# A change to a kernel

A Trainium2 kernel in raw Bass. Each change is traced through the code before it is run; then its result is given, and at the end why.

## The inputs

From the reference program:

~~~python
D_MODEL = 1024
BATCH = 1
SEQ = 512
DEPTH = 2
N_MEM = 256
EPS = 1e-6
POOL_WINDOWS = (2, 4, 8, 16)
POOL_MAX_W = max(POOL_WINDOWS)
POOL_GROUPS = len(POOL_WINDOWS)
POOL_WIDTH = D_MODEL // 2
POOL_GROUP_DIM = POOL_WIDTH // POOL_GROUPS
SGU_WIDTH = D_MODEL // 2
SGU_GROUPS = 4
SGU_GROUP_DIM = SGU_WIDTH // SGU_GROUPS
SGU_CHUNK = 128
EVEN_IN = POOL_WIDTH + 2 * SGU_WIDTH
DIL_HEADS = 8
DIL_HEAD_DIM = 64
DIL_WIDTH = DIL_HEADS * DIL_HEAD_DIM
DIL_PAIRS = ((128, 1), (512, 4), (2048, 16))
DIL_BLOCK = 128
ROPE_THETA = 500000.0
ROPE_DIM = DIL_HEAD_DIM // 4
RET_HEADS = 4
RET_HEAD_DIM = 128
RET_WIDTH = RET_HEADS * RET_HEAD_DIM
RET_CHUNK = 128
RET_THETA = 10000.0
ODD_SIZES = (DIL_WIDTH, DIL_WIDTH, DIL_WIDTH, RET_WIDTH, RET_WIDTH, RET_WIDTH, RET_WIDTH)
ODD_IN = sum(ODD_SIZES)
XATTN_HEADS = 4
XATTN_HEAD_DIM = D_MODEL // XATTN_HEADS
D_FF = -(-8 * D_MODEL // (3 * 256)) * 256
N_EVEN = (DEPTH + 1) // 2
N_ODD = DEPTH // 2
_drawn_inputs = setup_inputs
def setup_inputs(seed: int = 0) -> dict:
    key = jax.random.key(seed)
    ks = iter(jax.random.split(key, 32))
    f32 = jnp.float32
    def normal(shape, fan_in):
        return jax.random.normal(next(ks), shape, f32) * (fan_in ** -0.5)
    def gain(shape):
        return 1.0 + 0.02 * jax.random.normal(next(ks), shape, f32)
    return {
        "x": jax.random.normal(next(ks), (BATCH, SEQ, D_MODEL), f32),
        "mem": jax.random.normal(next(ks), (BATCH, N_MEM, D_MODEL), f32),
        "even_mix_norm": gain((N_EVEN, D_MODEL)),
        "even_w_in": normal((N_EVEN, D_MODEL, EVEN_IN), D_MODEL),
        "pool_w": normal((N_EVEN, POOL_GROUPS, POOL_GROUP_DIM, POOL_GROUP_DIM), POOL_GROUP_DIM),
        "pool_scale": gain((N_EVEN, POOL_WIDTH)),
        "sgu_norm": gain((N_EVEN, SGU_WIDTH)),
        "sgu_w": normal((N_EVEN, SGU_GROUPS, SGU_CHUNK, SGU_CHUNK), SGU_CHUNK),
        "sgu_b": gain((N_EVEN, SGU_GROUPS, SGU_CHUNK)),
        "even_w_out": normal((N_EVEN, POOL_WIDTH + SGU_WIDTH, D_MODEL), POOL_WIDTH + SGU_WIDTH),
        "odd_mix_norm": gain((N_ODD, D_MODEL)),
        "odd_w_in": normal((N_ODD, D_MODEL, ODD_IN), D_MODEL),
        "odd_w_out": normal((N_ODD, DIL_WIDTH + RET_WIDTH, D_MODEL), DIL_WIDTH + RET_WIDTH),
        "xattn_norm": gain((DEPTH, D_MODEL)),
        "mem_norm": gain((DEPTH, D_MODEL)),
        "xattn_wq": normal((DEPTH, D_MODEL, D_MODEL), D_MODEL),
        "xattn_wkv": normal((DEPTH, D_MODEL, 2 * D_MODEL), D_MODEL),
        "xattn_wo": normal((DEPTH, D_MODEL, D_MODEL), D_MODEL),
        "ffn_norm": gain((DEPTH, D_MODEL)),
        "ffn_w_gate_up": normal((DEPTH, D_MODEL, 2 * D_FF), D_MODEL),
        "ffn_w_down": normal((DEPTH, D_FF, D_MODEL), D_FF),
        "final_norm": gain((D_MODEL,)),
    }
def setup_inputs(seed=0):
    import zlib
    import numpy as np
    out = dict(_drawn_inputs(seed))
    spreads = {}
    factors = {'even_mix_norm': 3.057,
     'pool_scale': 4.463,
     'sgu_norm': 8.0,
     'sgu_b': 6.559,
     'odd_mix_norm': 4.555,
     'xattn_norm': 8.0,
     'mem_norm': 8.0,
     'ffn_norm': 3.24,
     'final_norm': 2.754}
    for name, (base, spread) in spreads.items():
        noise = np.random.default_rng([zlib.crc32(name.encode()), seed]).standard_normal(out[name].shape)
        drawn = base * np.exp(spread * noise) if base else spread * noise
        out[name] = __import__('jax').numpy.asarray(drawn.astype(out[name].dtype))
    for name, factor in factors.items():
        out[name] = (out[name] * factor).astype(out[name].dtype)
    return out
~~~

## The kernel

This version passes the check below. Parts that the changes do not touch are left out, as marked.

~~~python
from contextlib import ExitStack
import numpy as np
import concourse.bass as bass
from concourse import mybir
F32 = mybir.dt.float32
F32R = mybir.dt.float32r
ACT = mybir.ActivationFunctionType
ALU = mybir.AluOpType
AX = mybir.AxisListType
P = 128
D = 1024
S = 512
M = 256
KT = D // P
TT = S // P
MT = M // P
DFF = 2816
FT = DFF // P
# ... lines 19 to 25 left out
DIL_H, RET_H, X_H = 8, 4, 4
DH = 64
NEG = -1e30
U_V, U_A, U_OUT0, U_MIX0 = 0, 4, 12, 20
U_DV, U_DQK, U_RV, U_RQK, U_RG, U_OUT1, U_MIX1 = 0, 4, 12, 16, 24, 28, 36
# ... lines 31 to 38 left out
A_V, A_A, A_U, A_POOL, A_SGU, A_OUT0, A_MIX0 = 0, 4, 8, 12, 16, 20, 28
B_V, B_QK, B_RV, B_D, B_R, B_OUT1, B_MIX1 = 0, 4, 12, 16, 32, 36, 44
A_K, A_XV, A_KV = 0, 8, 12
A_Q, A_XO, A_O, A_X = 0, 8, 16, 24
# ... lines 43 to 47 left out
C_EVEN, C_ODD, C_XN, C_FN, C_MN, C_PS, C_ALL = 0, 8, 16, 32, 48, 64, 68
def aux_plan():
    who, at = [], {}
    def add(name, s):
        at[name] = len(who)
        who.extend(s)
    add("mem", "vvvv")
    add("mem row", "v")
    add("x", "a" * 8)
    add(("row", 0), "v")
    for layer in range(LAYERS):
        if layer:
            add(("mean", 3), "v")
# ... lines 61 to 69 left out
        add(("mean", 3 * layer + 1), "v")
        add(("row", 3 * layer + 1), "v")
        add(("xs", layer, 0), "aa")
        add(("xs", layer, 1), "aa")
        order_x(lambda h: add(("xs", layer, h), "aa"), lambda h: add(("xt", layer, h), "aa"), lambda h: None)
        add(("mean", 3 * layer + 2), "v")
        add(("row", 3 * layer + 2), "v")
    add("out", "v" * 8)
# ... lines 78 to 87 stand in the diff
        if h + 1 < RET_H:
            scores(h + 1)
        values(h)
        if h:
            turn(h - 1)
    turn(RET_H - 1)
def side_units(h):
# ... lines 95 to 100 left out
def program(nc, d):
    who, aux_at = aux_plan()
    with ExitStack() as ctx:
        def sem(name):
            return ctx.enter_context(nc.semaphore(name))
        def fixed(name, shape, dt=F32):
            return ctx.enter_context(nc.sbuf_tensor(name, shape, dt))
        base = (nc.sbuf_base + 31) // 32 * 32
        fixed("arena", [P, 120 * 256])
        def at(name, kib, shape, dt=F32):
            return nc.alloc_sbuf_tensor_at(name, shape, dt, offset=int(base + kib * 1024))
# ... lines 112 to 115 left out
        x_tok = at("x_tok", 0, [P, TT, D])
        mem_tok = at("mem_tok", 16, [P, MT, D])
# ... lines 118 to 122 left out
        pool_w = at("pool_w", 74.5, [P, 4, P])
        sgu_b = at("sgu_b", 76.5, [P, 4, P])
        sgu_g = at("sgu_g", 78.5, [P, S])
        junk = at("junk", 84, [P, D])
        mem_hi = at("mem_hi", 32, [P, KT, M], F32R)
        mem_lo = at("mem_lo", 40, [P, KT, M], F32R)
        xk = at("xk", 48, [P, KT, M])
# ... lines 130 to 136 stand in the diff
        cs_r = at("cs_r", 32, [P, 2, S])
        decay012 = at("decay012", 32, [P, 3, S])
        band = at("band", 38, [P, S])
        tv_d = at("tv_d", 40, [P, TT, S])
        tq = at("tq", 48, [P, 8, S])
        tv = at("tv", 64, [P, TT, S])
        cs_d = at("cs_d", 72, [P, 2, S])
# ... lines 144 to 148 left out
        y_tok = at("y_tok", 88, [P, TT, D])
# ... lines 150 to 167 left out
        ssq_m = fixed("ssq_m", [P, MT])
        ssq_v = fixed("ssq_v", [P, TT])
        var_e = fixed("var_e", [P, TT])
        var_m = fixed("var_m", [P, MT])
        var_v = fixed("var_v", [P, TT])
        rstd_tok = fixed("rstd_tok", [P, TT])
        rstd_m = fixed("rstd_m", [P, MT])
# ... lines 175 to 183 left out
        auxs = [ctx.enter_context(nc.psum_tensor(f"aux{i}", [P, 512], F32)) for i in range(4)]
        raw_in = [sem(f"raw_in{i}") for i in range(RING)]
        hi_ready = sem("hi_ready")
        lo_ready = sem("lo_ready")
        unit_used = sem("unit_used")
        acc_done = sem("acc_done")
        acc_drained = sem("acc_drained")
# ... lines 191 to 198 stand in the diff
        fin_in = sem("fin_in")
        const_set = sem("const_set")
        ws_masked = sem("ws_masked")
        x_sq = sem("x_sq")
        sq_ready = sem("sq_ready")
        sq_added = sem("sq_added")
        uhi_ready = sem("uhi_ready")
        u_ready = sem("u_ready")
        var_ready = sem("var_ready")
        rstd_ready = sem("rstd_ready")
# ... lines 209 to 226 left out
        dve_step = sem("dve_step")
        max_ready = sem("max_ready")
        exp_ready = sem("exp_ready")
        p_ready = sem("p_ready")
        pt_ready = sem("pt_ready")
        in_ready = sem("in_ready")
        rvar_ready = sem("rvar_ready")
# ... lines 234 to 240 stand in the diff
        def aux_free(eng, t):
            if t >= 4:
                w = who[t - 4]
                eng.wait_ge(aux_free_v if w == "v" else aux_free_a, who[:t - 3].count(w))
        def slot_free(eng, n, i=None):
            ends, count = used[n]
            eng.wait_ge(acc_done if ends else unit_used, lin(count, i, RING))
        PHX, PHM1 = (8, 24), 16
        XMAX, DMAX = (0, 2 * X_H + TT * DIL_H), 2 * X_H
        SILU = (0, FT + RET_H)
        ROUND = {0: 1, 1: 3, 2: 4, 3: 5, 4: 6, 5: 7, 6: 8}
        def freed_v(t):
            return who[:t + 1].count("v")
# ... lines 254 to 267 left out
        def kv_used(a):
            rows_used(a + A_K, KT)
            cols_used(a + A_XV, MT)
            cols_used(a + A_XV + MT, MT)
        for layer in range(LAYERS):
            a = MIX_ACC[layer]
            if layer == 0:
# ... lines 275 to 277 left out
                rows_used(a + A_OUT0, KT)
            else:
# ... lines 280 to 283 left out
                    for r in side_units(h):
                        if r is not None:
                            used.append((True, a + B_D + r[1] + 1))
                rows_used(a + B_OUT1, KT)
                kv_used(KV_ACC[1])
            rows_used(X_ACC[layer] + A_Q, KT)
            rows_used(X_ACC[layer] + A_O, KT)
# ... lines 291 to 300 stand in the diff
                    sp.wait_ge(lo_ready, i * RING + (j - RING + 1))
# ... lines 302 to 308 stand in the diff
        def _(act):
            def split(n, i=None):
                if n >= UNITS:
                    return
                s = n % RING
                act.wait_ge(raw_in[s], lin(16 * (n // RING + 1), i, 16))
                if n >= RING:
                    slot_free(act, n - RING, i)
                act.activation(w_hi[:, s, :], raw[:, s, :], ACT.Copy).then_inc(hi_ready, 1)
            def residual(norm, j, gcol, t):
                act.wait_ge(acc_drained, t + 1)
# ... lines 320 to 323 left out
                if gcol is not None:
                    act.activation(u_hi[:, j, :], hT[:, j, :], ACT.Copy, scale=vecs[:, gcol + j:gcol + j + 1])\
                        .then_inc(uhi_ready, 1)
            def mem_hi_part(layer, j):
                act.wait_ge(aux_free_v, freed_v(aux_at["mem"] + j // 2))
                act.activation(mem_hi[:, j, :], memT[:, j, :], ACT.Copy,
                               scale=vecs[:, C_MN + 8 * layer + j:C_MN + 8 * layer + j + 1]).then_inc(mhi_ready, 1)
# ... lines 331 to 338 stand in the diff
            act.dma_start(sgu_b[:, :, :], d["sgu_b"].rearrange("p (g t) -> p g t", g=4)).then_inc(c0_in, 16)
# ... lines 340 to 346 stand in the diff
            for n in range(1, LEAD):
                split(n)
            for t in range(MT):
                if t:
                    act.wait_ge(x_sq, t)
                act.activation(junk[:, :], mem_tok[:, t, :], ACT.Square, accum_out=ssq_m[:, t:t + 1]).then_inc(x_sq, 1)
            for j in range(KT):
                split(j + LEAD)
                if 2 <= j < 2 + TT:
                    act.wait_ge(x_in, 16 * TT)
                    act.wait_ge(x_sq, MT + j - 2)
                    act.activation(junk[:, :], x_tok[:, j - 2, :], ACT.Square, accum_out=ssq[:, j - 2:j - 1])\
                        .then_inc(x_sq, 1)
            for j in range(KT):
                split(KT + j + LEAD)
                t = aux_at["x"] + j
                act.wait_ge(aux_done, t + 1)
                act.activation(hT[:, j, :], auxs[t % 4][:, :], ACT.Copy).then_inc(aux_free_a, 1)
                act.wait_ge(aux_free_a, freed_a(t))
                act.activation(u_hi[:, j, :], hT[:, j, :], ACT.Copy, scale=vecs[:, C_EVEN + j:C_EVEN + j + 1])\
# ... lines 367 to 370 left out
            for t in range(TT):
                act.wait_ge(acc_drained, a0 + A_V + t + 1)
                act.activation(vn[:, t, :], vn[:, t, :], ACT.Gelu_apprx_tanh).then_inc(vgelu, 1)
                act.wait_ge(vgelu, t + 1)
                if t == 0:
                    act.wait_ge(x_sq, TT + MT)
# ... lines 377 to 380 left out
            for g in range(4):
                split(u0 + g + 8 + LEAD)
                act.wait_ge(acc_drained, a0 + A_U + g + 1)
                act.activation(uu[:, g, :], uu[:, g, :], ACT.Gelu_apprx_tanh).then_inc(ugelu, 1)
            for g in range(4):
                act.wait_ge(acc_done, a0 + A_POOL + g + 1)
                y_hi_part(g, accs[(a0 + A_POOL + g) % 4][:, :], scale=vecs[:, C_PS + g:C_PS + g + 1])
            for g in range(4):
                act.wait_ge(y_full, g + 1)
                y_hi_part(4 + g, tmp[:, g % 2, :])
            def out_phase(layer, norm, u0, a0, gcol, with_mem=False):
# ... lines 392 to 399 stand in the diff
                    for q in range(TT):
                        act.wait_ge(max_ready, XMAX[layer] + 2 * h + q // 2 + 1)
                        t = aux_at["xs", layer, h] + q // 2
                        ins = act.activation(xp[:, h % 2, q, :], auxs[t % 4][:, (q % 2) * M:(q % 2 + 1) * M], ACT.Exp,
                                             bias=nmax[:, h % 2, q:q + 1], accum_out=psums[:, h % 2, q:q + 1])
                        if q % 2:
                            ins.then_inc(aux_free_a, 1)
                def turned(h):
# ... lines 408 to 414 stand in the diff
                        act.wait_ge(acc_done, t + 1)
                        y_hi_part(2 * h + e, accs[t % 4][:, :])
                for j in range(KT):
# ... lines 418 to 427 stand in the diff
                u0, a0 = F_UNIT[layer], F_ACC[layer]
                pr0 = layer * FT
                if layer == LAYERS - 1:
                    act.dma_start(fin_g, d["final_g"]).then_inc(fin_in, 16)
                def group(g, i=None):
                    for e in range(2):
                        pair = 2 * g + e
# ... lines 435 to 438 left out
                        if g or e:
                            idx = pair - 1 if i is None else i * 2 + (pair - 1)
                            act.activation(act_hi[:, idx, :], tmp[:, 2 + (pair - 1) % 2, :], ACT.Copy).then_inc(ahi_ready, 1)
                        if not g and not e:
                            split(n + 1 + LEAD)
                        act.wait_ge(acc_drained, lin(a0 + 2 * pair + 1, i, 4))
# ... lines 445 to 452 left out
                act.activation(act_hi[:, FT - 1, :], tmp[:, 3, :], ACT.Copy).then_inc(ahi_ready, 1)
# ... lines 454 to 458 left out
            def odd_mixer():
# ... lines 460 to 464 left out
                def partners(r, t, far):
                    act.wait_ge(acc_drained, t + 1)
                    if r >= 2:
                        act.wait_ge(rot_ready, r - 1)
                    for q in range(0, P, far):
                        o = q + far if q // far % 2 == 0 else q - far
                        ins = act.activation(tmp[q:q + far, 2 + r % 2, :], tmp[o:o + far, r % 2, :], ACT.Copy)
# ... lines 472 to 479 left out
                def turned(h):
                    for e, (o, w) in enumerate(((0, 512), (512, 512), (1024, 256))):
                        t = aux_at["dt", h] + e
                        act.wait_ge(aux_done, t + 1)
                        act.activation(dpt[:, o:o + w], auxs[t % 4][:, 0:w], ACT.Copy).then_inc(aux_free_a, 1)
                def side(place):
# ... lines 486 to 489 left out
                    else:
                        act.wait_ge(acc_drained, a0 + B_D + c + 1)
# ... lines 492 to 501 left out
                for h in range(DIL_H):
                    turned(h)
# ... lines 504 to 517 left out
                for h in range(RET_H):
                    act.wait_ge(aux_free_v, freed_v(aux_at["rt", h]))
                    y_hi_part(4 + h, tmp[:, 2 + h % 2, :])
            out_phase(0, 1, MIX_UNIT[0] + U_OUT0, MIX_ACC[0] + A_OUT0, C_XN)
            cross_attention(0)
            ffn(0)
            odd_mixer()
            out_phase(1, 4, MIX_UNIT[1] + U_OUT1, MIX_ACC[1] + B_OUT1, C_XN + 8, with_mem=True)
            for n in range(U_KV):
# ... lines 527 to 532 stand in the diff
            pool.memset(mean_w[:, :], 1.0 / D).then_inc(const_set, 1)
            pool.memset(mexp[:, :], -0.5).then_inc(const_set, 1)
            pool.memset(a_pad[:, :, 0:PAD], 0.0).then_inc(const_set, 1)
            pool.wait_ge(const_set, 4)
            def power(dst, src, n):
                pool.tensor_tensor(dst, src, mexp[:, 0:n], ALU.pow).then_inc(rstd_ready, 1)
            def norm_power(norm):
                pool.wait_ge(aux_free_v, freed_v(aux_at["mean", norm]))
                power(rstd_tok[:, :], var_e[:, :], TT)
# ... lines 542 to 549 left out
            power(rstd_m[:, :], var_m[:, :], MT)
            pool.wait_ge(var_ready, 2)
            power(rstd_tok[:, :], var_e[:, :], TT)
# ... lines 553 to 556 left out
            for g, win in enumerate(WINDOWS):
                pool.wait_ge(acc_drained, MIX_ACC[0] + A_A + g + 1)
# ... lines 559 to 598 left out
        def _(dve):
# ... lines 600 to 618 left out
            def y_lo_part(j, src, count, ready, scale=None):
                dve.wait_ge(part_hi, count)
                if scale is None:
                    ins = dve.tensor_tensor(y_lo[:, j, :], src, y_hi[:, j, :].bitcast(F32), ALU.subtract)
                else:
                    ins = dve.scalar_tensor_tensor(out=y_lo[:, j, :], in0=src, scalar=scale,
                                                   in1=y_hi[:, j, :].bitcast(F32), op0=ALU.mult, op1=ALU.subtract)
                ins.then_inc(ready, 1)
            def mean_to_var(norm):
                t = aux_at["mean", norm]
                dve.wait_ge(aux_done, t + 1)
                dve.tensor_scalar(var_e[:, :], auxs[t % 4][:, 0:TT], EPS, None, ALU.add).then_inc(aux_free_v, 1)
            def make_diag(norm):
                dve.wait_ge(rstd_ready, ROUND[norm] + 1)
                for t in range(TT):
                    ins = dve.tensor_scalar(diag[:, t * P:(t + 1) * P], ident[:, :], rstd_tok[:, t:t + 1], None,
                                            ALU.mult)
                ins.then_inc(diag_ready, 1)
            def make_row(norm):
                t = aux_at["row", norm]
                dve.wait_ge(aux_done, t + 1)
                dve.tensor_copy(rstd_row[:, :], auxs[t % 4][:, :]).then_inc(aux_free_v, 1)
                dve.wait_ge(aux_free_v, freed_v(t))
            def scaled(t, dst, sems=None, f=None):
# ... lines 643 to 648 left out
                ins.then_inc(acc_drained, 1)
            def scaled_tok(t, dst, i):
                dve.wait_ge(acc_done, t + 1)
                dve.tensor_scalar(dst, acc(t)[:, :], rstd_tok[:, i:i + 1], None, ALU.mult).then_inc(acc_drained, 1)
            def mem_lo_part(layer, j):
                c = C_MN + 8 * layer + j
                dve.wait_ge(mhi_ready, 8 * layer + j + 1)
                dve.scalar_tensor_tensor(out=mem_lo[:, j, :], in0=memT[:, j, :], scalar=vecs[:, c:c + 1],
                                         in1=mem_hi[:, j, :].bitcast(F32), op0=ALU.mult, op1=ALU.subtract)\
                    .then_inc(mlo_ready, 1)
            def out_tile(j):
                k = aux_at["out"] + j
# ... lines 661 to 664 left out
                dve.tensor_tensor(y_tok[:, :, w], auxs[k % 4][:, :].rearrange("p (t f) -> p t f", t=TT),
                                  fin_g[:, w].rearrange("p (a f) -> p a f", a=1).broadcast_to([P, TT, P]),
                                  ALU.mult).then_inc(aux_free_v, 1)
            def residual_phase(layer, norm, a0, u0, per, gcol, with_mem=False):
                for j in range(KT):
                    for e in range(per):
                        split(u0 + per * j + e + LEAD)
                    dve.wait_ge(acc_done, a0 + j + 1)
                    dve.tensor_tensor(hT[:, j, :], hT[:, j, :], acc(a0 + j)[:, :], ALU.add).then_inc(acc_drained, 1)
                    if gcol is not None and j:
# ... lines 675 to 682 stand in the diff
                t = KV_ACC[layer] + j
                dve.wait_ge(acc_done, t + 1)
                if j < KT:
                    ins = dve.tensor_tensor(xk[:, j, :], acc(t)[:, 0:M], rstd_mrow[:, :], ALU.mult)
                else:
                    c, m = (j - KT) // MT, (j - KT) % MT
                    ins = dve.tensor_scalar(xv[:, m, c * S:(c + 1) * S], acc(t)[:, :], rstd_m[:, m:m + 1], None,
                                            ALU.mult)
                ins.then_inc(acc_drained, 1)
            for t in range(4):
                k = aux_at["mem"] + t
                dve.wait_ge(aux_done, k + 1)
                dve.tensor_copy(memT[:, 2 * t:2 * t + 2, :], auxs[k % 4][:, :].rearrange("p (a b) -> p a b", a=2))\
                    .then_inc(aux_free_v, 1)
                if t == 0:
                    split(0)
            dve.wait_ge(aux_free_v, freed_v(aux_at["mem"] + 3))
            for j in range(KT):
                mem_lo_part(0, j)
            for n in range(1, LEAD):
                split(n)
            dve.wait_ge(x_sq, MT)
            dve.tensor_scalar(var_m[:, :], ssq_m[:, :], 1.0 / D, EPS, ALU.mult, ALU.add).then_inc(var_ready, 1)
            for j in range(KT):
                split(j + LEAD)
                if j == 0:
                    dve.wait_ge(rstd_ready, 1)
                    for t in range(MT):
# ... lines 711 to 713 left out
                if j == 1:
                    t = aux_at["mem row"]
                    dve.wait_ge(aux_done, t + 1)
                    dve.tensor_copy(rstd_mrow[:, :], auxs[t % 4][:, 0:M]).then_inc(aux_free_v, 1)
                    dve.wait_ge(aux_free_v, freed_v(t))
# ... lines 719 to 721 left out
                if j == 6:
                    dve.wait_ge(x_sq, MT + TT)
                    dve.tensor_scalar(var_e[:, 0:TT], ssq[:, 0:TT], 1.0 / D, EPS, ALU.mult, ALU.add)\
                        .then_inc(var_ready, 1)
                    make_diag(0)
            for j in range(KT):
# ... lines 728 to 730 left out
                if j % 4 == 3:
                    for m in range(MT):
                        kv_drain(0, KT + (j // 4) * MT + m)
# ... lines 734 to 752 left out
            for g in range(4):
# ... lines 754 to 759 left out
                if g == 1:
                    dve.wait_ge(rstd_ready, 3)
# ... lines 762 to 768 left out
            for g in range(4):
                t = a0 + A_POOL + g
                y_lo_part(g, acc(t)[:, :], g + 1, acc_drained, scale=vecs[:, C_PS + g:C_PS + g + 1])
            for g in range(4):
                t = a0 + A_SGU + g
                dve.wait_ge(acc_done, t + 1)
                if g >= 2:
                    dve.wait_ge(y_ready, g - 1)
                dve.tensor_tensor(tmp[:, g % 2, :].rearrange("p (n t) -> p n t", n=TT),
                                  acc(t)[:, :].rearrange("p (n t) -> p n t", n=TT),
                                  sgu_b[:, g:g + 1, :].broadcast_to([P, TT, P]), ALU.add).then_inc(acc_drained, 1)
                dve.wait_ge(acc_drained, t + 1)
                dve.wait_ge(ugelu, g + 1)
                dve.tensor_tensor(tmp[:, g % 2, :], tmp[:, g % 2, :], uu[:, g, :], ALU.mult).then_inc(y_full, 1)
                if g:
                    y_lo_part(4 + g - 1, tmp[:, (g - 1) % 2, :], 4 + g, y_ready)
            y_lo_part(7, tmp[:, 1, :], 8, y_ready)
            residual_phase(0, 1, a0 + A_OUT0, u0 + U_OUT0, 1, C_XN)
            def cross_attention(layer):
                norm = 3 * layer + 1
                a0, u0 = X_ACC[layer], X_UNIT[layer]
                if layer:
# ... lines 791 to 798 left out
                    for j in range(KT):
                        split(KV_UNIT[1] + KT + j + LEAD)
                        if j % 4 == 3:
                            for m in range(MT):
                                kv_drain(1, KT + (j // 4) * MT + m)
                def maxima(h):
                    for q in range(2):
                        t = aux_at["xs", layer, h] + q
                        dve.wait_ge(aux_done, t + 1)
                        dve.tensor_reduce(nmax[:, h % 2, 2 * q:2 * q + 2],
                                          auxs[t % 4][:, :].rearrange("p (a b) -> p a b", a=2), AX.X, ALU.max,
                                          negate=True).then_inc(max_ready, 1)
                def normalise(h):
                    dve.wait_ge(aux_free_a, freed_a(aux_at["xs", layer, h] + 1))
# ... lines 813 to 818 left out
                def parts(h):
                    for e in range(2):
                        t = a0 + A_XO + 2 * h + e
                        y_lo_part(2 * h + e, acc(t)[:, :], PHX[layer] + 2 * h + e + 1, acc_drained)
                for j in range(KT):
# ... lines 824 to 830 left out
                    scaled(a0 + A_Q + j, xq[:, j, :], f=float(256) ** -0.5)
# ... lines 832 to 834 left out
                for h in range(X_H):
                    if h + 2 < X_H:
                        maxima(h + 2)
                    parts(h)
                    if h + 2 < X_H:
                        normalise(h + 2)
                residual_phase(layer, 3 * layer + 2, a0 + A_O, u0 + KT, 1, C_FN + 8 * layer)
            def ffn(layer):
# ... lines 843 to 850 left out
                def group(g, i=None):
                    for e in range(2):
# ... lines 853 to 862 left out
                        dve.tensor_tensor(tmp[:, e, :], acc(tg)[:, :], rstd_row[:, :], ALU.mult)\
                            .then_inc(acc_drained, 1)
# ... lines 865 to 869 left out
                        dve.tensor_tensor(tmp[:, 2 + e, :], acc(tg + 1)[:, :], rstd_row[:, :], ALU.mult)\
                            .then_inc(acc_drained, 1)
                        dve.wait_ge(silu_ready, lin(SILU[layer] + pair + 1, i, 2))
                        dve.wait_ge(acc_drained, lin(tg + 2, i, 4))
# ... lines 874 to 881 left out
            def odd_mixer():
# ... lines 883 to 890 left out
                def masked(h):
                    for i in range(TT):
                        t = aux_at["ds", h] + i
                        o, w = ROWS[i]
                        dve.wait_ge(aux_done, t + 1)
                        dve.scalar_tensor_tensor(out=dp[:, h % 2, o:o + w], in0=auxs[t % 4][:, 0:w],
                                                 scalar=float(DH) ** -0.5, in1=band[:, S - w:S], op0=ALU.mult,
                                                 op1=ALU.add).then_inc(aux_free_v, 1)
                    for i in range(TT):
                        t = aux_at["ds", h] + i
                        o, w = ROWS[i]
                        dve.wait_ge(aux_free_v, freed_v(t))
# ... lines 903 to 913 left out
                def decayed(h):
                    for e, kts in enumerate(((0,), (1, 3), (2,))):
                        t = aux_at["rs", h] + e
                        dve.wait_ge(aux_done, t + 1)
                        for kt in kts:
                            o, w = BLOCK[kt]
                            c = 384 if kt == 3 else 0
                            ins = dve.tensor_tensor(inner[:, h % 2, o:o + w], auxs[t % 4][:, c:c + w],
                                                    decay(h)[:, 0:w], ALU.mult)
                        ins.then_inc(aux_free_v, 1)
# ... lines 924 to 961 left out
                for h in range(DIL_H):
# ... lines 963 to 968 left out
                    if h % 2:
                        t = a0 + B_D + 2 * h
                        y_lo_part(h // 2, acc(t)[:, :], PHM1 + h // 2 + 1, acc_drained)
# ... lines 972 to 976 left out
                def head_norm(h):
# ... lines 978 to 990 left out
                    ins.then_inc(acc_drained, 1)
                def gated(h):
                    t = aux_at["rt", h]
                    dve.wait_ge(aux_done, t + 1)
                    dve.wait_ge(silu_ready, FT + h + 1)
                    dve.tensor_tensor(tmp[:, 2 + h % 2, :], auxs[t % 4][:, :], gate[:, h, :], ALU.mult)\
                        .then_inc(aux_free_v, 1)
                for h in range(RET_H):
# ... lines 999 to 1001 left out
                    if h:
                        gated(h - 1)
                        y_lo_part(4 + h - 1, tmp[:, 2 + (h - 1) % 2, :], PHM1 + 4 + h, y_ready)
                gated(3)
                y_lo_part(7, tmp[:, 3, :], PHM1 + 8, y_ready)
                residual_phase(1, 4, a0 + B_OUT1, u0 + U_OUT1, 1, C_XN + 8, with_mem=True)
            cross_attention(0)
            ffn(0)
            odd_mixer()
            cross_attention(1)
            ffn(1)
            out_tile(KT - 1)
# ... lines 1014 to 1022 stand in the diff
                pe.matmul(out, w_h, x_h, start=first, stop=False)
                pe.matmul(out, w_h, x_l, start=False, stop=False)
                return pe.matmul(out, w_l, x_h, start=False, stop=last)
            def acc_free(t, i=None):
                if t >= 4:
                    pe.wait_ge(acc_drained, lin(t - 3, i, 4))
            def weights_in(n, i=None):
                pe.wait_ge(lo_ready, lin(n + 1, i, RING))
            def rows_unit(n, t, x_h, x_l, i=None, before=None, k0=0, kn=KT, last=True):
# ... lines 1032 to 1036 left out
                for k in range(kn):
                    if before is not None:
                        before(k0 + k)
# ... lines 1040 to 1043 left out
            def cols_units(n0, t0, x_h, x_l, tiles, before=None, after=None):
                for q in range(4):
# ... lines 1046 to 1048 left out
                    for kk in range(2):
                        k = 2 * q + kk
                        if before is not None:
                            before(k)
                        w = slice(kk * 512, (kk + 1) * 512)
                        for m in range(tiles):
                            if k == 0:
                                acc_free(t0 + m)
                            tok = slice(m * P, (m + 1) * P)
                            out = accs[(t0 + m) % 4][:, :]
# ... lines 1059 to 1067 left out
            def mean(norm):
                t = aux_at["mean", norm]
# ... lines 1070 to 1072 left out
                for i in range(TT):
                    out, tok = auxs[t % 4][:, i:i + 1], slice(i * P, (i + 1) * P)
# ... lines 1075 to 1077 left out
            def row(norm):
                t = aux_at["row", norm]
                aux_free(pe, t)
                pe.wait_ge(diag_ready, norm + 2)
                pe.matmul(auxs[t % 4][:, :], ones[:, :], diag, start=True, stop=True).then_inc(aux_done, 1)
            def stats_after(norm):
                def f(q):
                    if q == 0:
                        mean(norm)
# ... lines 1087 to 1090 left out
                return lambda k: pe.wait_ge(u_ready, 8 * norm + k + 1)
            def kv_proj(layer, after=None):
                a0, u0 = KV_ACC[layer], KV_UNIT[layer]
                for j in range(KT):
                    rows_unit(u0 + j, a0 + A_K + j, mem_hi, mem_lo,
                              before=(lambda k: pe.wait_ge(mlo_ready, 8 * layer + k + 1)) if j == 0 else None)
                    if after is not None:
# ... lines 1098 to 1104 stand in the diff
                for e in range(2):
                    for m in range(MT):
                        c = e * M + m * P
                        j = 2 * t + e
                        ins = pe.transpose(auxs[k % 4][:, c:c + P], mem_tok[:, m, j * P:(j + 1) * P], ident[:, :])
                ins.then_inc(aux_done, 1)
            def turn_x(j):
                t = aux_at["x"] + j
                aux_free(pe, t)
                for i in range(TT):
                    ins = pe.transpose(auxs[t % 4][:, i * P:(i + 1) * P], x_tok[:, i, j * P:(j + 1) * P], ident[:, :])
                ins.then_inc(aux_done, 1)
            a0, u0 = KV_ACC[0], KV_UNIT[0]
            for j in range(KT):
                rows_unit(u0 + j, a0 + A_K + j, mem_hi, mem_lo,
                          before=(lambda k: pe.wait_ge(mlo_ready, k + 1)) if j == 0 else None)
                if j == 1:
                    t = aux_at["mem row"]
# ... lines 1123 to 1125 left out
                    pe.matmul(auxs[t % 4][:, 0:M], ones[:, :], diag[:, 0:M], start=True, stop=True)\
# ... lines 1127 to 1130 left out
            cols_units(u0 + KT, a0 + A_XV, mem_hi, mem_lo, MT)
            for j in range(4, 8):
                turn_x(j)
            cols_units(u0 + KT + 4, a0 + A_XV + 2, mem_hi, mem_lo, MT, after=lambda q: row(0) if q == 1 else None)
            a0, u0 = MIX_ACC[0], MIX_UNIT[0]
            cols_units(u0 + U_V, a0 + A_V, u_hi, u_lo, TT, before=u_in(0))
# ... lines 1137 to 1153 left out
            def out_unit(u0, t0, j, k0, k1, before=None):
                n, t = u0 + j, t0 + j
                s = n % RING
                if k0 == 0:
                    weights_in(n)
                    acc_free(t)
                for k in range(k0, k1):
                    if before is not None:
                        before(k)
                    w = slice(k * P, (k + 1) * P)
                    ins = three(accs[t % 4][:, :], w_hi[:, s, w], w_lo[:, s, w], y_hi[:, k, :], y_lo[:, k, :],
# ... lines 1165 to 1183 stand in the diff
                        for e in range(2):
                            i = 2 * c + e
                            for k in range(2):
                                ins = pe.matmul(auxs[t % 4][:, e * M:(e + 1) * M],
                                                xq[:, 2 * h + k, i * P:(i + 1) * P], xk[:, 2 * h + k, :],
                                                start=(k == 0), stop=(k == 1))
                        ins.then_inc(aux_done, 1)
                def turn(h):
                    pe.wait_ge(p_ready, (X_H + DIL_H) * layer + h + 1)
                    for k in range(MT):
                        t = aux_at["xt", layer, h] + k
                        aux_free(pe, t)
                        for i in range(TT):
                            ins = pe.transpose(auxs[t % 4][:, i * P:(i + 1) * P], xp[:, h % 2, i, k * P:(k + 1) * P],
                                               ident[:, :])
                        ins.then_inc(aux_done, 1)
                def values(h):
                    pe.wait_ge(aux_free_a, freed_a(aux_at["xt", layer, h] + 1))
                    for e in range(2):
                        t = a0 + A_XO + 2 * h + e
# ... lines 1204 to 1219 stand in the diff
                              before=(lambda k: pe.wait_ge(acc_drained, a0 + A_XO + k + 1)) if j == 0 else None)
            def turn_out(j):
                k = aux_at["out"] + j
                aux_free(pe, k)
                pe.wait_ge(acc_drained, F_ACC[1] + A_DN + j + 1)
                for t in range(TT):
                    ins = pe.transpose(auxs[k % 4][:, t * P:(t + 1) * P], hT[:, j, t * P:(t + 1) * P], ident[:, :])
                ins.then_inc(aux_done, 1)
            def ffn(layer):
                norm = 3 * layer + 2
                u0, a0 = F_UNIT[layer], F_ACC[layer]
                def group(g, i=None):
                    for e in range(4):
                        rows_unit(u0 + 4 * g + e, a0 + 4 * g + e, u_hi, u_lo, i,
                                  before=u_in(norm) if g == 0 and e == 0 else None)
# ... lines 1235 to 1240 left out
                for j in range(KT):
                    for e, kn in enumerate((8, 8, 6)):
                        rows_unit(u0 + F_DN + 3 * j + e, a0 + A_DN + j, act_hi, act_lo, k0=8 * e, kn=kn,
                                  last=(e == 2),
                                  before=(lambda k: pe.wait_ge(act_ready, FT * layer + k + 1)) if j == 0 else None)
                    if layer == LAYERS - 1 and j:
                        turn_out(j - 1)
            def odd_mixer():
                a0, u0 = MIX_ACC[1], MIX_UNIT[1]
                cols_units(u0 + U_DV, a0 + B_V, u_hi, u_lo, TT, before=u_in(3), after=stats_after(3))
                for j in range(8):
                    rows_unit(u0 + U_DQK + j, a0 + B_QK + j, u_hi, u_lo)
                def scores(h):
                    q0 = DH * (h % 2)
                    pe.wait_ge(rot_ready, 5 + h // 2)
                    for i in range(TT):
                        t = aux_at["ds", h] + i
                        aux_free(pe, t)
                        pe.matmul(auxs[t % 4][:, 0:(i + 1) * P], tq_d[q0:q0 + DH, h // 2, i * P:(i + 1) * P],
                                  tk_d[q0:q0 + DH, h // 2, 0:(i + 1) * P], start=True, stop=True)\
                            .then_inc(aux_done, 1)
                def turn(h):
                    pe.wait_ge(p_ready, X_H + h + 1)
                    for e, kts in enumerate(((0,), (1, 3), (2,))):
                        t = aux_at["dt", h] + e
                        aux_free(pe, t)
                        for kt in kts:
                            c = 384 if kt == 3 else 0
                            for i in range(kt, TT):
                                o = ROWS[i][0] + kt * P
                                ins = pe.transpose(auxs[t % 4][:, c + (i - kt) * P:c + (i - kt + 1) * P],
                                                   dp[:, h % 2, o:o + P], ident[:, :])
                        ins.then_inc(aux_done, 1)
                def values(h):
# ... lines 1275 to 1278 left out
                    pe.wait_ge(aux_free_a, freed_a(aux_at["dt", h] + 2))
# ... lines 1280 to 1285 left out
                def ret_scores(h):
                    for e, kts in enumerate(((0,), (1, 3), (2,))):
                        t = aux_at["rs", h] + e
                        aux_free(pe, t)
                        for kt in kts:
                            c, w = (384 if kt == 3 else 0), BLOCK[kt][1]
                            ins = pe.matmul(auxs[t % 4][:, c:c + w], tq[:, 4 + h, kt * P:(kt + 1) * P],
# ... lines 1293 to 1299 left out
                for h in range(DIL_H):
                    turn(h)
# ... lines 1302 to 1311 left out
                def ret_values(h):
                    t = a0 + B_R + h
                    acc_free(t)
                    pe.wait_ge(aux_free_v, freed_v(aux_at["rs", h] + 2))
# ... lines 1316 to 1321 left out
                def ret_turn(h):
                    t = aux_at["rt", h]
                    aux_free(pe, t)
                    pe.wait_ge(acc_drained, a0 + B_R + h + 1)
                    for i in range(TT):
                        ins = pe.transpose(auxs[t % 4][:, i * P:(i + 1) * P], tmp[:, h % 2, i * P:(i + 1) * P],
                                           ident[:, :])
                    ins.then_inc(aux_done, 1)
                def start_out(j):
                    out_unit(u0 + U_OUT1, a0 + B_OUT1, j, 0, KT // 2)
                def turn_and_start(h):
                    if h == 2:
                        start_out(1)
                    ret_turn(h)
# ... lines 1336 to 1342 stand in the diff
            cross_attention(1)
            ffn(1)
            turn_out(KT - 1)
            mean(6)
def rotary_tables(dims, half, theta, order):
    inv = (1.0 / np.power(np.float32(theta), np.arange(half, dtype=np.float32) / np.float32(half))).astype(np.float32)
    ang = (np.arange(S, dtype=np.float32)[:, None] * inv[None, :]).astype(np.float32).astype(np.float64)
# ... lines 1350 to 1374 left out
def weight_units(w):
# ... lines 1376 to 1387 left out
    def put_kv(layer):
        put(rows(w["xattn_wkv"][layer][:, 0:D]))
        put(cols(w["xattn_wkv"][layer][:, D:]))
    for layer in range(LAYERS):
# ... lines 1392 to 1396 left out
        else:
            put(cols(odd[:, 1024:1536]))
            put(rows(odd[:, 0:1024].reshape(D, -1, DH)[:, :, DIL_ORDER].reshape(D, 1024)))
# ... lines 1400 to 1414 left out
def kernel(**inputs):
# ... lines 1416 to 1422 left out
    arrays["mem"] = np.ascontiguousarray(w["mem"])
# ... lines 1424 to 1426 left out
        axis=1))
# ... lines 1428 to 1431 left out
    arrays["final_g"] = np.ascontiguousarray(np.broadcast_to(w["final_norm"][None], (P, D)))
# ... lines 1433 to 1435 left out
    d["out"] = nc.dram_tensor("out_h", (1, S, D), F32, kind="ExternalOutput").ap()
# ... lines 1437 to 1439 left out
~~~

## The check

Each version is built for the chip and then run in the instruction-level simulator with its race detector on. The run must end, and the outputs must be finite and agree with the reference within bounds. A version can fail by a data race, a semaphore race, a deadlock, NaN or inf, wrong values, a read of memory that it has not written, or a refusal by the build. The simulator fills memory that was never written with NaN and refuses most reads of bytes that still belong to an earlier tile.

## Change 1, to the kernel above

~~~diff
--- before.py
+++ after.py
@@ -78,10 +78,12 @@
     add(("mean", 6), "v")
     return who, at
 def order_x(scores, turn, values):
+    turn(0)
     for h in range(X_H):
-        turn(h)
         if h + 2 < X_H:
             scores(h + 2)
+        if h + 1 < X_H:
+            turn(h + 1)
         values(h)
 def order_ret(scores, values, turn):
     for h in range(RET_H):
@@ -130,7 +132,7 @@
         xv = at("xv", 56, [P, MT, D])
         xq = at("xq", 64, [P, KT, S])
         xp = at("xp", 80, [P, 2, TT, M])
-        xpt = at("xpt", 32, [P, MT, S])
+        xpt = at("xpt", 32, [P, 2, MT, S])
         tq_d = at("tq_d", 8, [P, 4, S])
         tk_d = at("tk_d", 24, [P, 4, S])
         gate = at("gate", 8, [P, 4, S])
@@ -191,8 +193,8 @@
         aux_done = sem("aux_done")
         aux_free_v = sem("aux_free_v")
         aux_free_a = sem("aux_free_a")
+        mem_in = sem("mem_in")
         x_in = sem("x_in")
-        mem_in = sem("mem_in")
         c0_in = sem("c0_in")
         c1_in = sem("c1_in")
         c2_in = sem("c2_in")
@@ -234,7 +236,8 @@
         rrstd_ready = sem("rrstd_ready")
         y_full = sem("y_full")
         y_ready = sem("y_ready")
-        out_ready = sem("out_ready")
+        out_ready_v = sem("out_ready_v")
+        out_ready_a = sem("out_ready_a")
         out_in = sem("out_in")
         def lin(c, i, k):
             return c if i is None else i * k + c
@@ -291,10 +294,14 @@
             rows_used(F_ACC[layer], 2 * FT)
             rows_used(F_ACC[layer] + A_DN, KT, 3)
         assert len(used) == UNITS
+        mem_rows = d["mem"].rearrange("a (t p) n -> p (a t) n", p=P)
         block = ctx.enter_context(nc.Block())
         @block.sync
         def _(sp):
+            sp.dma_start(mem_tok[:, :, 0:D // 2], mem_rows[:, :, 0:D // 2]).then_inc(mem_in, 16)
             for j in range(RING):
+                if j == 1:
+                    sp.wait_ge(mem_in, 16 * 4)
                 sp.dma_start(raw[:, j, :], d["weights"][j]).then_inc(raw_in[j], 16)
             with sp.Fori(1, UNITS // RING) as i:
                 for j in range(RING):
@@ -302,7 +309,7 @@
                     sp.dma_start(raw[:, j, :], d["weights"][bass.ds(i * RING + j, 1)].rearrange("a p n -> p (a n)"))\
                         .then_inc(raw_in[j], 16)
             for t in range(TT):
-                sp.wait_ge(out_ready, t + 1)
+                sp.wait_ge(out_ready_a if t % 2 else out_ready_v, t // 2 + 1)
                 sp.dma_start(d["out"][0, t * P:(t + 1) * P, :], y_tok[:, t, :]).then_inc(out_in, 16)
             sp.wait_ge(out_in, 16 * TT)
         @block.scalar
@@ -331,8 +338,9 @@
             def y_hi_part(j, src, scale=1.0):
                 act.activation(y_hi[:, j, :], src, ACT.Copy, scale=scale).then_inc(part_hi, 1)
             act.dma_start(ident[:, :], d["ident"]).then_inc(mem_in, 16)
-            act.dma_start(mem_tok[:, :, :], d["mem"].rearrange("a (t p) n -> p (a t) n", p=P)).then_inc(mem_in, 16)
+            act.dma_start(mem_tok[:, :, D // 2:], mem_rows[:, :, D // 2:]).then_inc(mem_in, 16)
             act.dma_start(vecs[:, :], d["vecs"]).then_inc(mem_in, 16)
+            act.wait_ge(mem_in, 16 * 4)
             for t in range(TT):
                 act.dma_start(x_tok[:, t, :], d["x"][0, t * P:(t + 1) * P, :]).then_inc(x_in, 16)
             act.dma_start(sgu_g[:, :], d["sgu_g"]).then_inc(c0_in, 16)
@@ -340,7 +348,6 @@
             act.dma_start(ws_t[:, :, :], d["ws_t"]).then_inc(c0_in, 16)
             act.dma_start(pool_w[:, :, :], d["pool_w"]).then_inc(c0_in, 16)
             act.dma_start(invcnt[:, :, :], d["invcnt"].rearrange("p (g t) -> p g t", g=4)).then_inc(c0_in, 16)
-            act.wait_ge(mem_in, 16 * 3)
             split(0)
             for j in range(KT):
                 mem_hi_part(0, j)
@@ -392,8 +399,9 @@
                 for j in range(KT):
                     split(u0 + j + LEAD)
                     residual(norm, j, gcol, a0 + j)
-                    if with_mem:
-                        mem_hi_part(layer, j)
+                    if with_mem and j < KT // 2:
+                        mem_hi_part(layer, 2 * j)
+                        mem_hi_part(layer, 2 * j + 1)
             def cross_attention(layer):
                 a0, u0 = X_ACC[layer], X_UNIT[layer]
                 def exps(h):
@@ -408,7 +416,7 @@
                     for k in range(MT):
                         t = aux_at["xt", layer, h] + k
                         act.wait_ge(aux_done, t + 1)
-                        act.activation(xpt[:, k, :], auxs[t % 4][:, :], ACT.Copy).then_inc(aux_free_a, 1)
+                        act.activation(xpt[:, h % 2, k, :], auxs[t % 4][:, :], ACT.Copy).then_inc(aux_free_a, 1)
                 def parts(h):
                     for e in range(2):
                         t = a0 + A_XO + 2 * h + e
@@ -418,10 +426,12 @@
                     split(u0 + j + LEAD)
                     if j in (4, 6):
                         exps(j // 2 - 2)
+                turned(0)
                 for h in range(X_H):
-                    turned(h)
                     if h + 2 < X_H:
                         exps(h + 2)
+                    if h + 1 < X_H:
+                        turned(h + 1)
                     parts(h)
                 out_phase(layer, 3 * layer + 2, u0 + KT, a0 + A_O, C_FN + 8 * layer)
             def ffn(layer):
@@ -527,6 +537,11 @@
                 split(KV_UNIT[1] + n + LEAD)
             cross_attention(1)
             ffn(1)
+            act.wait_ge(aux_free_v, freed_v(aux_at["mean", 6]))
+            act.wait_ge(rstd_ready, ROUND[6] + 1)
+            for t in range(1, TT, 2):
+                act.activation(y_tok[:, t, :], y_tok[:, t, :], ACT.Copy, scale=rstd_tok[:, t:t + 1])\
+                    .then_inc(out_ready_a, 1)
         @block.gpsimd
         def _(pool):
             pool.memset(ones[:, :], 1.0).then_inc(const_set, 1)
@@ -675,8 +690,9 @@
                         u_lo_part(norm, j - 1, gcol)
                     if norm == 6 and j:
                         out_tile(j - 1)
-                    if with_mem:
-                        mem_lo_part(layer, j)
+                    if with_mem and j < KT // 2:
+                        mem_lo_part(layer, 2 * j)
+                        mem_lo_part(layer, 2 * j + 1)
                 if gcol is not None:
                     u_lo_part(norm, KT - 1, gcol)
             def kv_drain(layer, j):
@@ -1014,9 +1030,9 @@
             mean_to_var(6)
             dve.wait_ge(rstd_ready, ROUND[6] + 1)
             dve.wait_ge(aux_free_v, freed_v(aux_at["mean", 6]))
-            for t in range(TT):
+            for t in range(0, TT, 2):
                 dve.tensor_scalar(y_tok[:, t, :], y_tok[:, t, :], rstd_tok[:, t:t + 1], None, ALU.mult)\
-                    .then_inc(out_ready, 1)
+                    .then_inc(out_ready_v, 1)
         @block.tensor
         def _(pe):
             def three(out, w_h, w_l, x_h, x_l, first, last):
@@ -1098,7 +1114,7 @@
                         after(j)
                 for c in range(2):
                     cols_units(u0 + KT + 4 * c, a0 + A_XV + 2 * c, mem_hi, mem_lo, MT)
-            pe.wait_ge(mem_in, 16 * 3)
+            pe.wait_ge(mem_in, 16 * 4)
             for t in range(4):
                 k = aux_at["mem"] + t
                 aux_free(pe, k)
@@ -1165,19 +1181,24 @@
                                 k == 0, k == KT - 1)
                 if k1 == KT:
                     ins.then_inc(acc_done, 1)
-            def out_proj(u0, t0, y_in, begun):
-                for j in range(KT):
-                    out_unit(u0, t0, j, KT // 2 if j < begun else 0, KT, before=y_in if j == 0 else None)
+            def out_proj(u0, t0, y_in):
+                for j in range(3):
+                    out_unit(u0, t0, j, KT // 2, KT - 1, before=y_in if j == 0 else None)
+                for j in range(3):
+                    out_unit(u0, t0, j, KT - 1, KT, before=y_in if j == 0 else None)
+                for j in range(3, KT):
+                    out_unit(u0, t0, j, 0, KT)
             for j in range(3):
                 out_unit(u0 + U_OUT0, a0 + A_OUT0, j, 0, KT // 2,
                          before=(lambda k: pe.wait_ge(acc_drained, a0 + A_POOL + k + 1)) if j == 0 else None)
-            out_proj(u0 + U_OUT0, a0 + A_OUT0, lambda k: pe.wait_ge(y_ready, k - 3), begun=3)
+            out_proj(u0 + U_OUT0, a0 + A_OUT0, lambda k: pe.wait_ge(y_ready, k - 3))
             def cross_attention(layer):
                 norm = 3 * layer + 1
                 a0, u0 = X_ACC[layer], X_UNIT[layer]
                 if layer:
                     kv_proj(1, after=stats_after(norm))
                 def scores(h):
+                    pe.wait_ge(acc_drained, a0 + A_Q + 2 * h + 2)
                     for c in range(2):
                         t = aux_at["xs", layer, h] + c
                         aux_free(pe, t)
@@ -1204,16 +1225,14 @@
                         acc_free(t)
                         for k in range(MT):
                             ins = pe.matmul(accs[t % 4][:, :], xv[:, k, (2 * h + e) * P:(2 * h + e + 1) * P],
-                                            xpt[:, k, :], start=(k == 0), stop=(k == MT - 1))
+                                            xpt[:, h % 2, k, :], start=(k == 0), stop=(k == MT - 1))
                         ins.then_inc(acc_done, 1)
                 for j in range(KT):
                     rows_unit(u0 + j, a0 + A_Q + j, u_hi, u_lo, before=u_in(norm) if j == 0 else None)
                     if not layer:
                         stats_after(norm)(j)
                     if j in (3, 5):
-                        pe.wait_ge(acc_drained, a0 + A_Q + j - 1)
                         scores((j - 3) // 2)
-                pe.wait_ge(acc_drained, a0 + A_Q + KT)
                 order_x(scores, turn, values)
                 for j in range(KT):
                     rows_unit(u0 + KT + j, a0 + A_O + j, y_hi, y_lo,
@@ -1336,7 +1355,7 @@
                     if h in (1, 2):
                         start_out({1: 0, 2: 2}[h])
                 order_ret(ret_scores, ret_values, turn_and_start)
-                out_proj(u0 + U_OUT1, a0 + B_OUT1, lambda k: pe.wait_ge(y_ready, 4 + k - 3), begun=3)
+                out_proj(u0 + U_OUT1, a0 + B_OUT1, lambda k: pe.wait_ge(y_ready, 4 + k - 3))
             cross_attention(0)
             ffn(0)
             odd_mixer()
~~~

### Trace

1. Hunks in order.
- `order_x`: `turn(0)` is hoisted and `turn(h + 1)` now precedes `values(h)`. This touches the aux plan, the aux banks and PE issue order.
- `xpt` becomes `[P, 2, MT, S]` at 32 KiB.
- The `mem_in` declaration moves.
- `out_ready` is split into `_v` and `_a`.
- `mem_rows` is new: SP loads half of `mem_tok` and waits `mem_in` 64 before `raw` j=1.
- The SP output loop waits on two semaphores.
- ACT loads the other half of `mem`, and its `mem_in` wait moves ahead of the x loads with value 64.
- `out_phase` and `residual_phase` do two mem parts per trip for j<4.
- ACT `turned` and the head order change.
- ACT scales the odd `y_tok` tiles, DVE the even ones.
- PE waits `mem_in` 64.
- `out_proj` splits off k=7 for the first three tiles.
- `scores` gets its own `acc_drained` wait, and two outer waits go.
- `values` reads `xpt[:, h % 2]`.

2. Aux order. Trips give turn0; scores2, turn1, values0; scores3, turn2, values1; turn3, values2; values3. The plan calls the same `order_x`, so its sequence is xs0 xs1 xt0 xs2 xt1 xs3 xt2 xt3, two entries each. ACT frees in the order exps0, exps1, turned0, exps2, turned1, exps3, turned2, turned3. That is the plan's order, so each `aux_free_a` count names the right entries.

3. Deadlock by hand. Each entry reuses the bank of the entry four earlier.
- turn0 needs xs0 freed, and scores2 needs xs1 freed: exps0 and exps1.
- turn1 needs xt0 freed by turned0, and p_ready for head 1. DVE's printed loop normalises only `h + 2`, so heads 0 and 1 must be normalised in left-out lines 832 to 834 before it. Neither depends on values0.
- turn2 needs xt1 freed and `normalise(2)`. DVE trip 0 is maxima2, parts0, normalise2. parts0 needs ACT parts0, which needs values0, and PE issued values0 before scores3 and turn2. ACT reaches parts0 after turned0, exps2 and turned1, all fed by PE work before values0. No cycle.
- turn3 sits in PE trip 2 and needs normalise3, from DVE trip 1: maxima3 (scores3, PE trip 1), parts1 (values1, PE trip 1). This closes as well.

4. Does the early turned overwrite `xpt`? turned1 writes half 1 while values0 reads half 0. turned2 writes half 0 in ACT trip 1, after `parts(0)` waited `acc_done` for both values0 tiles. turned3 writes half 1 after parts1. On the read side, values(h) waits `freed_a(xt h + 1)`, which counts every free through turned(h). Clean.

5. `xp` reuse. exps2 writes `xp` half 0 after turned0, which waited `aux_done` for both xt0 transposes. exps3 writes half 1 after turned1 in ACT order. `nmax` half 0 is rewritten by maxima2 after normalise0 had waited for exps0, and half 1 by maxima3 after normalise1. Both orders stay intact.

6. `xpt` footprint. 2·2·512·4 = 8192 bytes, so 32 to 40 KiB; the growth covers 36 to 40. Printed tenants there are `mem_hi` (32 to 40), `decay012` (32 to 38) and `band` (38 to 40). `mem_hi` is read by kv matmuls that PE issues before turn0; matmuls complete in program order, and turned0 waits a later `aux_done`. `decay012` and `band` belong to the odd mixer. Could a constants load for `band` be in flight during attention 0? Its DMA line is left out, so the printed code cannot show it; `cs_r` at 32 already had to stay clear of the old `xpt`. After attention 1 only the FFN follows, and ACT parts3 has waited for the last `xpt` read. Some risk remains only in unseen lines.

7. Removed `acc_drained` waits. `scores(h)` reads `xq` tiles 2h and 2h+1 and waits a0+A_Q+2h+2: 2, 4, 6, 8. The first two equal the old j−1 for j=3 and 5. values0 relied on the old full wait only for banks: t = a0+8, and `acc_free` requires a0+5, which is the tile four back. Later values tiles have their own waits. Nothing is left uncovered.

8. `out_proj`. j=0,1,2 run k=4..6 with `y_ready` 1..3 (layer 1: 5..7). Then j=0 k=7 waits 4 (or 8), and 1 and 2 follow in PE order. Each tile has its own bank through t%4, and k=0 starts were done by the early `out_unit` calls, so no group clears another's bits. `acc_done` comes at k1=KT in the order 0,1,2, then 3..7. `acc_free` for tile 3 asks for t0+0 drained; tile 4, in tile 0's bank, asks for tile 0 and one more count as before. Weight slots of tiles 0..2 are released only by `acc_done`, and all three units were already admitted at the early start. y parts do not depend on these tiles. No hang.

9. Mem parts doubled. At j, ACT first passes `acc_drained` a0+j+1 and then writes `mem_hi` 2j and 2j+1. At j=0 that value means DVE has finished all of retention, including the `decay012` and `band` readers. DVE's `mem_lo` 2j+1 waits `mhi_ready` 8+2j+2, given by ACT trip j, which needs the DVE add of trip j, issued earlier. At j=3, parts 6 and 7 complete the eight. `mem_lo` at 40 to 48 covers `tv_d`, whose PE readers precede the output matmuls DVE waited for. Counts seen by PE stay 9..16 in order.

10. Memory load. `mem_in` receives SP half, ident, ACT half and vecs: 64. PE, ACT and SP all wait for 64, the full sum, so no partial count is trusted although two queues contribute. Halves 0..511 and 512..1023 are disjoint and complete. SP's wait before `raw` j=1 depends on ACT DMAs issued with no earlier wait. ACT's wait precedes `mem_hi_part`'s use of `vecs`. DVE starts from `aux_done`, behind PE's wait.

11. Output tail. Does ACT see finished `y_tok`? `aux_free_v` at `freed_v(mean 6)` is the last v entry, after all eight out frees, incremented by DVE in order on engine instructions. `rstd_ready` at `ROUND[6] + 1` = 9 covers `rstd_tok`, the same value DVE waits for. ACT writes t=1,3 and DVE 0,2: disjoint. SP waits v1, a1, v2, a2, matching one increment per tile. A `[P,1]` SBUF scale with Copy is a legal ScalarE operand, and FP32 output in SBUF is fine.

12. Weighing. No fault follows from the printed lines. The riskiest new access is turned(h+1) writing `xpt` ahead of values(h); it is closed by the `h % 2` half and by `act.wait_ge(acc_done, t + 1)` in `parts`. The residue is a hidden tenant of 36 to 40 KiB. The forecast is a pass.

Verdict before the run: it passes the check (chance of passing: 86 in 100).

### Result

The version passed the check.

## Why change 1 passed

A near version failed with a data race:

~~~text
PsumBankConflict: PSUM bank conflict (core 0): PE WRITE(aux2) and the earlier DVE READ(aux2) both use PSUM bank 6, partitions 0-31, and nothing orders them: the earlier instruction is DVE instruction #179 and engine PE is only synchronized with DVE instructions through #178.
Prior Instruction I-2062 : DVE TensorReduce wait:S[aux_done]>=23 out=[dt.float32@nmax_set:[[8, 128], [1, 2]]] in=[dt.float32@aux2_set:[[512, 128], [256, 2], [1, 256]]] op=AluOpType.max axis=AxisListType.X negate=True  update:S[max_ready]++1
[cut]
~~~

From that version to this one:

~~~diff
--- before.py
+++ after.py
@@ -429,8 +429,8 @@
                 turned(0)
                 for h in range(X_H):
+                    if h + 2 < X_H:
+                        exps(h + 2)
                     if h + 1 < X_H:
                         turned(h + 1)
-                    if h + 2 < X_H:
-                        exps(h + 2)
                     parts(h)
                 out_phase(layer, 3 * layer + 2, u0 + KT, a0 + A_O, C_FN + 8 * layer)
~~~

`aux_free_a` is one counter, so an entry counts as freed only if ACT frees entries in plan order. Here `exps(h + 2)` comes before `turned(h + 1)`, matching `order_x`: xs2, xt1, xs3, xt2.

Numbering the printed plan gives xs2 = entries 22 and 23, xt1 = 24 and 25, xs3 = 26 and 27. The left-out lines appear to add nothing for layer 0, and the message's `aux_done` >=23 agrees: it is `maxima(2)`, q = 0, reading entry 22 in aux2 (22 % 4).

The near version ran `turned(1)` before `exps(2)`. Fourteen ACT frees precede entry 22. PE's `aux_free` for entry 26, also aux2, waits for the fifteenth. There the first xt1 copy supplied it, while nothing waited for DVE's read of entry 22. The message does not name the PE write's source; `scores(3)`, c = 0, is likely.

In this version the fifteenth free comes from `exps(2)`, after `act.wait_ge(max_ready, XMAX[layer] + 2 * h + q // 2 + 1)`, so the DVE read has ended too. The deciding rule, that a counter names an entry only in plan order, comes from the code; the conflict itself comes from the message, and the Trainium skill's PSUM page also makes a same-bank, same-quadrant overlap an error.

The trace in hindsight. The forecast was right. Step 2 decided it: "That is the plan's order, so each `aux_free_a` count names the right entries." It did not spell out that the same free also carries DVE's read through `max_ready`. Step 12 ranked the `xpt` halves as riskiest; the near run broke at the free order instead.

Step 8 is false in "`acc_free` for tile 3 asks for t0+0 drained": `acc_drained` reaching t0 means tile t0−1, four back, is drained; tile t0 is asked for by tile 4.

Step 3 leaned on left-out DVE lines for heads 0 and 1, step 6 on an unseen constants load, and step 8 on slot admission. The pass settles these doubts for the simulator; no chip run is shown.

To carry over. When a reorder touches a bank ring whose frees share one counter, write out the plan, the producer's order and each freeing engine's order, and compare them entry by entry. Check also that the free follows every other engine's read of that entry.
